# A change to a kernel

A Trainium2 kernel in Tile. Each change is traced through the code before it is run; then its result is given, and at the end why.

## The inputs

From the reference program:

~~~python
D_MODEL = 1024
BATCH = 1
SEQ = 1024
DEPTH = 1
DEC_BATCH = 8
DEC_SEQ = 8
PAST_LEN = 8192
PAGE_SIZE = 128
HEAD_DIM = 64
D_MIX = D_MODEL
D_A = D_MIX // 2
A_GROUPS = D_A // HEAD_DIM
CHUNK = 128
N_HEADS = (D_MIX - D_A) // HEAD_DIM
D_B = N_HEADS * HEAD_DIM
N_KV = 2
GQA = N_HEADS // N_KV
KV_COLS = N_KV * HEAD_DIM
CMP_BLOCK = 32
CMP_STRIDE = 16
CMP_RATIO = CMP_BLOCK // CMP_STRIDE
CMP_HIDDEN = 128
SLC_BLOCK = 64
TOP_N = 16
WINDOW = 512
ROPE_THETA = 10000.0
EPS = 1e-6
Q_BLOCK = 64
WIN_QBLOCK = 128
SCALE = HEAD_DIM ** -0.5
NEG = -1e30
FORCE = 1e9
D_IN = 3 * D_A + D_B + 6 * KV_COLS + 3 * N_HEADS + D_B
kernel_name = 'hymba_gmlp_nsa_decode_step'
_drawn_inputs = setup_inputs
def setup_inputs(seed: int = 0) -> dict:
    key = jax.random.key(seed)
    ks = jax.random.split(key, 17)
    n_pages = PAST_LEN // PAGE_SIZE
    n_used = DEC_BATCH * n_pages
    n_phys = n_used + max(1, n_used // 4)
    win_buf = min(WINDOW, PAST_LEN)
    def nrm(k, shape, scale):
        return jax.random.normal(k, shape, jnp.float32) * scale
    perm = jax.random.permutation(ks[4], n_phys)
    return {
        'x_prompt': nrm(ks[0], (BATCH, SEQ, D_MODEL), 1.0),
        'x_sample': nrm(ks[1], (DEC_BATCH, DEC_SEQ, D_MODEL), 1.0),
        'cache_kv': nrm(ks[2], (DEPTH, n_phys, PAGE_SIZE, 4, N_KV, HEAD_DIM), 1.0),
        'state_win': nrm(ks[3], (DEPTH, DEC_BATCH, win_buf, 2, N_KV, HEAD_DIM), 1.0),
        'page_table': perm[:n_used].reshape(DEC_BATCH, n_pages).astype(jnp.int32),
        'norm_g': 1.0 + nrm(ks[5], (DEPTH, D_MODEL), 0.02),
        'w_in': nrm(ks[6], (DEPTH, D_MODEL, D_IN), D_MODEL ** -0.5),
        'ln_g': 1.0 + nrm(ks[7], (DEPTH, D_A), 0.02),
        'ln_b': nrm(ks[8], (DEPTH, D_A), 0.02),
        'w_s': nrm(ks[9], (DEPTH, A_GROUPS, CHUNK, CHUNK), CHUNK ** -0.5),
        'b_s': 1.0 + nrm(ks[10], (DEPTH, A_GROUPS, CHUNK), 0.1),
        'cmp_pos': nrm(ks[11], (DEPTH, 2, CMP_BLOCK, HEAD_DIM), 0.1),
        'w_cmp1': nrm(ks[12], (DEPTH, 2, CMP_BLOCK * HEAD_DIM, CMP_HIDDEN), (CMP_BLOCK * HEAD_DIM) ** -0.5),
        'b_cmp1': nrm(ks[13], (DEPTH, 2, CMP_HIDDEN), 0.02),
        'w_cmp2': nrm(ks[14], (DEPTH, 2, CMP_HIDDEN, HEAD_DIM), CMP_HIDDEN ** -0.5),
        'w_out': nrm(ks[15], (DEPTH, D_MIX, D_MODEL), D_MIX ** -0.5),
        'final_g': 1.0 + nrm(ks[16], (D_MODEL,), 0.02),
    }
def setup_inputs(seed=0):
    import zlib
    import numpy as np
    out = dict(_drawn_inputs(seed))
    spreads = {}
    factors = {'cache_kv': 4.104,
     'ln_g': 2.831,
     'ln_b': 2.957,
     'cmp_pos': 5.563,
     'b_cmp1': 8.0,
     'final_g': 2.854}
    for name, (base, spread) in spreads.items():
        noise = np.random.default_rng([zlib.crc32(name.encode()), seed]).standard_normal(out[name].shape)
        drawn = base * np.exp(spread * noise) if base else spread * noise
        out[name] = __import__('jax').numpy.asarray(drawn.astype(out[name].dtype))
    for name, factor in factors.items():
        out[name] = (out[name] * factor).astype(out[name].dtype)
    return out
~~~

## The kernel

This version passes the check below. Parts that the changes do not touch are left out, as marked.

~~~python
from contextlib import ExitStack
import numpy as np
import concourse.bass as bass
import concourse.tile as tile
from concourse import mybir
from concourse.masks import make_identity
from concourse._compat import with_exitstack
F32 = mybir.dt.float32
F32R = mybir.dt.float32r
BF16 = mybir.dt.bfloat16
I32 = mybir.dt.int32
AF = mybir.ActivationFunctionType
ALU = mybir.AluOpType
AX = mybir.AxisListType
PSUM = bass.MemoryType.PSUM
DRAM = bass.MemoryType.DRAM
P = 128
SEQ = 1024
NS = 64
NB = 8
TD = 8
T = NS + SEQ
NT = 9
DM = 1024
KC = DM // P
DA = 512
HD = 64
PAST = 8192
EPS = 1e-6
NEG = -1e30
SCALE = 0.125
# ... lines 32 to 37 stand in the diff
    LAG = 0.1
    def __init__(self):
        self.t = {"PE": 0.0, "ACT": 0.0, "DVE": 0.0, "POOL": 0.0, "DMA": 0.0}
        self.busy = 0.0
        self.written, self.used, self.home, self.turn = {}, {}, {}, {}
# ... lines 43 to 45 left out
    def place(self, ap, pool, tag, bufs):
        k = self.turn.get((pool, tag), 0)
        self.turn[pool, tag] = k + 1
        home = self.home[self.name(ap)] = (pool, tag, k % bufs)
        self.used.setdefault(home, {})
    def free(self, pool, tag, bufs, ahead=0):
        return max(self.used.get((pool, tag, (self.turn.get((pool, tag), 0) + ahead) % bufs), {}).values(), default=0.0)
    def ready(self, ap):
        return self.written.get(self.name(ap), 0.0)
    def issue(self, eng, took, outs, ins, after=0.0):
# ... lines 56 to 66 left out
class Timed:
    def __init__(self, engine, name, clock):
        self.engine, self.label, self.clock, self.table = engine, name, clock, None
    def __getattr__(self, op):
        fn = getattr(self.engine, op)
# ... lines 72 to 85 left out
    def cost(self, op, out, ins, args, kw, outs):
# ... lines 87 to 100 left out
        if self.label == "ACT":
# ... lines 102 to 104 left out
            fn = args[2] if len(args) > 2 else None
# ... lines 106 to 111 left out
        self.pool, self.label, self.bufs, self.clock, self.count = pool, name, bufs, clock, {}
    def tile(self, shape, dtype, name, tag=None, bufs=None):
        kw = {k: v for k, v in (("tag", tag), ("bufs", bufs)) if v is not None}
        ap = self.pool.tile(shape, dtype, name=name, **kw)
        self.count[tag or name] = bufs or self.bufs
        self.clock.place(ap, self.label, tag or name, bufs or self.bufs)
        return ap
    def free(self, tag, ahead=0):
# ... lines 120 to 128 left out
):
    nc = tc.nc
    clock = Clock()
    V, A, G, TE, SY = (Timed(e, n, clock) for e, n in ((nc.vector, "DVE"), (nc.scalar, "ACT"), (nc.gpsimd, "POOL"),
                                                       (nc.tensor, "PE"), (nc.sync, "SP")))
    def pool(es, name, bufs=1, space=None, side=None):
        kw = {} if space is None else {"space": space}
        if side is not None:
            kw["side"] = side
        if space is not DRAM:
            kw["reuse_waits"] = "tile"
        return Pool(es.enter_context(tc.tile_pool(name=name, bufs=bufs, **kw)), name, bufs, clock)
# ... lines 141 to 144 left out
    dram = pool(ctx, "dram", 1, DRAM)
# ... lines 146 to 151 left out
    cp = pool(ctx, "cp")
    ident = cp.tile([P, P], F32, name="ident")
    make_identity(nc, ident)
    pers = pool(ctx, "pers")
    vn = pers.tile([P, NT, 256], F32, name="vn")
    gates = pers.tile([P, NT, 24], F32, name="gates")
    V.memset(gates[:, 0, :], 0.0)
# ... lines 159 to 165 stand in the diff
        pxT = pool(es, "pxT")
        puz = pool(es, "puz")
        pws = [pool(es, "pw0"), pool(es, "pw1")][::-1]
        praw = pool(es, "praw", 2)
        pk1 = pool(es, "pk1")
        ptmp = pool(es, "ptmp", 2)
        psA = pool(es, "psA", 4, PSUM)
        psT = pool(es, "psT", 4, PSUM)
        xh0 = pxT.tile([P, KC, NS + T], F32R, name="xh")
        xh = xh0[:, :, NS:]
        xl = pxT.tile([P, KC, T], F32R, name="xl")
        def rstd_of(ms):
            a, b, c = (ptmp.tile([P, NT], F32, name=f"rs{i}", tag=f"rs{i}", bufs=4)[:, :ms.shape[1]] for i in range(3))
            V.tensor_scalar(a, ms, EPS, None, op0=ALU.add)
# ... lines 180 to 182 left out
        def newton(a, b, c):
            V.tensor_tensor(b, c, c, op=ALU.mult)
            V.tensor_tensor(b, b, a, op=ALU.mult)
            V.tensor_scalar(b, b, -0.5, 1.5, op0=ALU.mult, op1=ALU.add)
            V.tensor_tensor(c, c, b, op=ALU.mult)
            return c
        def load_w(c0, n, perm=None):
# ... lines 190 to 193 left out
        def load_raw(c0, n, perm=None, low=(V, V)):
# ... lines 195 to 199 left out
            for half in range(2):
                raw = praw.tile([P, 4, 280], F32, name="wraw", tag="wraw")
# ... lines 202 to 214 left out
        def proj_tok(w, n, evac, tiles=(1, 2, 3, 4, 5, 6, 7, 8, 0)):
            wh, wl = w
            for t in tiles:
                c0, m = tok_cols(t)
# ... lines 219 to 234 left out
        with ExitStack() as es2:
            px = pool(es2, "px", 2)
# ... lines 237 to 244 left out
            X = {}
# ... lines 246 to 253 left out
            def square(t):
                n, (xt, cuts) = tok_cols(t)[1], X[t]
                sq = px.tile([P, DM], BF16, name="sq", tag="sq", bufs=1)
                for i, cs in enumerate(cuts):
                    A.activation(sq[:n, cs], xt[:n, cs], AF.Square, scale=1.0 / 32,
                                 accum_out=ss2 if i else ss[:n, t:t + 1])
            def root_a(t):
                rs = [ptmp.tile([P, NT], F32, name=f"rs{i}", tag=f"rs{i}", bufs=4)[:, :1] for i in range(3)]
# ... lines 262 to 265 left out
            def root_b(t):
                rs = X[t][2]
# ... lines 268 to 302 left out
            turn = (1, 2, 3, 4, 5, 6, 7, 8, 0)
            with tc.manual_schedule(engines={mybir.EngineType.PE, mybir.EngineType.Activation, mybir.EngineType.DVE}):
# ... lines 305 to 319 left out
                for i, t in enumerate(turn):
# ... lines 321 to 333 left out
                    if i == 1:
                        w_v0 = load_raw(C_V, 256, low=(G, G))
# ... lines 336 to 340 left out
            with tc.high_priority(-3000):
                onb = px.tile([P, 9], F32, name="onb", bufs=1)
                SY.dma_start(onb[:, 8:9], c_gather[:, 8:9])
                for q in range(4):
                    for m in range(4):
                        r0 = 32 * q + 8 * m
                        SY.dma_start(onb[r0:r0 + 8, 0:8],
                                     c_gather[32 * q:32 * q + 32, 0:8].rearrange("(n m) k -> m n k", m=4)[m])
                ptb = px.tile([P, P, 4], I32, name="ptb", tag="sq", bufs=1)
                SY.dma_start(ptb.rearrange("p a b -> p (a b)"),
# ... lines 351 to 364 stand in the diff
        late = pool(es, "late")
        aT = pk1.tile([P, 4, T], F32, name="aT")
        cosB = late.tile([P, NT, 64], F32, name="cosB")
        sinB = late.tile([P, NT, 64], F32, name="sinB")
# ... lines 369 to 374 left out
        SY.dma_start(lngB, ln_g[0:1, :].to_broadcast([P, 512]))
        SY.dma_start(lnbB, ln_b[0:1, :].to_broadcast([P, 512]))
# ... lines 377 to 381 left out
        for g in range(8):
            SY.dma_start(bsB[(g % 2) * 64:(g % 2) * 64 + 64, g // 2, :], b_s[0, g:g + 1, :].to_broadcast([64, P]))
        es3 = es.enter_context(ExitStack())
# ... lines 385 to 401 left out
        def ln_mix(t):
            c0, n = tok_cols(t)
# ... lines 404 to 496 left out
                st = ptmp.tile([P, 6], F32, name="st", tag="st")
# ... lines 498 to 507 left out
        for p_ in range(4):
# ... lines 509 to 529 left out
        def ev_q(i):
            def f(cb, t0, n, acc):
# ... lines 532 to 542 left out
                for j, x in ((0, q), (1, r)):
                    SY.dma_start(q_scr[j, :, g, t0:t0 + n], x)
                    if t0 == 0:
                        V.tensor_copy(qsT[:, j, g, :], x[:, 0:NS])
# ... lines 547 to 556 left out
        def ev_zb(i):
            def f(cb, t0, n, acc):
                s = puz.tile([P, 364], F32, name="uz", tag="uz", bufs=3)
                A.activation(s[:, :n], acc[:, :n], AF.Silu)
                SY.dma_start(b_scr[:, 2 * i + cb, t0:t0 + n], s[:, :n])
            return f
        w_zb1 = load_w(0, 256, perm=[(C_ZB + h * 256 + g * 64, 64) for g in (2, 3) for h in (0, 1)])
        proj_col(w_zb0, 2, ev_zb(0))
        proj_col(w_zb1, 2, ev_zb(1))
# ... lines 566 to 576 stand in the diff
    zlast = pers2.tile([P, 4, P], F32, name="zlast")
    def keys_T(kv_t, kt):
        pk = psP.tile([P, 4, P], F32, name="pk3", tag="p")
        for i in range(4):
            TE.transpose(pk[:, i, :], kv_t[:, i, 0:P], ident)
        A.copy(kt, pk.rearrange("p a t -> p (a t)"))
        return kt
    def probs_T(Pt, n, pT, copy=None):
        m = Pt.shape[1] // n
        pp_ = psP.tile([P, 4, P], F32, name="pp3", tag="p")
        for i in range(m):
            TE.transpose(pp_[:n, i, :], Pt[:, i * n:i * n + n], ident)
        (copy or V.tensor_copy)(pT[:n, :m], pp_[:n, :m])
        return [pT[:n, i, :] for i in range(m)]
    def weighted(o, pTs, vals, first, last):
        for i, pT in enumerate(pTs):
            for r in range(4):
                TE.matmul(o[r * 32:r * 32 + 32, :], pT[:, r * 32:r * 32 + 32],
                          vals[r // 2][i][:, (r % 2) * 64:(r % 2) * 64 + 64],
                          start=(first and i == 0), stop=(last and i == len(pTs) - 1), tile_position=(0, r * 32))
    with ExitStack() as es:
# ... lines 598 to 617 left out
        expm = c2.tile([P, P], F32, name="expm")
        rows = cache_kv.rearrange("l n t (c k) h d -> (l n t c) (k h d)", c=2)
# ... lines 620 to 673 left out
        for h in range(2):
            hs = slice(h * 64, h * 64 + 64)
# ... lines 676 to 710 left out
        def window(p_):
            st = st_w[:, p_]
            kvw = pt2.tile([P, 2, 4, 256], F32, name="kvw", tag="G", bufs=1)
            kvt, kts = [kvw[:, b2] for b2 in range(2)], []
# ... lines 715 to 720 left out
            for b2 in range(2):
                yield [kvw], [tp]
                kts.append(keys_T(kvt[b2], pat.tile([P, 512], F32, name="ktw", tag="WT", bufs=2)))
# ... lines 724 to 729 left out
            ps = psP.tile([P, 512], F32, name="psw", tag="p")
# ... lines 731 to 747 left out
            for k in range(2):
                A.activation(Sn[:, k * NS:k * NS + NS], Sn[:, k * NS:k * NS + NS], AF.Exp, bias=st[:, 2, k:k + 1],
                             accum_out=st[:, 1, k:k + 1])
# ... lines 751 to 761 left out
        def pair_tail(p_, G2, kcT, vc):
# ... lines 763 to 782 left out
            ps = psP.tile([P, 512], F32, name="ps", tag="p")
# ... lines 784 to 806 left out
            for cc in range(4):
                for r in range(4):
                    TE.matmul(po[r * 32:r * 32 + 32, :64], pcT[:, cc, r * 32:r * 32 + 32],
                              vc[r // 2][:, cc, (r % 2) * 64:(r % 2) * 64 + 64],
                              start=(cc == 0), stop=(cc == 3), tile_position=(0, r * 32))
            yield [po], []
            V.tensor_scalar(ocmp[:, p_, :], po[:, :64], gs[:, p_, 0:1], None, op0=ALU.mult)
        def selection():
            yield [imp], []
            scores = pt2.tile([P, 512], F32, name="scores", tag="pc", bufs=1)
            sc, sd, selb, m8 = (scores[:, i * 136:i * 136 + (136 if i < 3 else 16)] for i in range(4))
# ... lines 818 to 820 left out
            V.reduce_sum(sc[:, 1:127], imp[:, 5:509].rearrange("p (j a) -> p j a", a=4), axis=AX.X)
            V.tensor_tensor(sc[:, 1:127], sc[:, 1:127], imp[:, 4:508].rearrange("p (j a) -> p j a", a=4)[:, :, 0],
                            op=ALU.add)
            V.max(m8[:, 0:8], sc)
            V.match_replace(sd, m8[:, 0:8], sc, -3e38)
            V.max(m8[:, 8:16], sd)
            V.match_replace(sc, m8[:, 8:16], sd, -3e38)
            V.tensor_scalar(selb, sc, -1e37, NEG, op0=ALU.is_ge, op1=ALU.mult)
            for p_ in range(4):
# ... lines 830 to 842 stand in the diff
            Rt, U = {}, {}
            def load(n):
                R = Rt[n] = pr.tile([P, 4, 512], F32, name="R", tag="R")
                G.indirect_dma_start(R.rearrange("p j e -> p (j e)"), None, fours,
                                     bass.IndirectOffsetOnAxis(idx[:, n:n + 1], axis=0))
# ... lines 848 to 858 left out
            def product(qi, acc, kv_, j):
                Uv = U[qi, kv_].rearrange("p j (h b) n -> p j b h n", h=2)
                for db in range(2):
                    for r_ in range(2):
                        TE.matmul(acc[:, kv_], w1[:, 2 * kv_ + r_, 2 * j + db, :], Uv[:, j, db, :, r_:r_ + 128],
# ... lines 864 to 898 left out
                        G2 = pt2.tile([P, 2, 2, 512], F32, name="G", tag="G", bufs=1)
# ... lines 900 to 909 left out
        def prompt_attention():
# ... lines 911 to 923 left out
            def prep_split(Q):
                Q["qh"] = pq.tile([P, 8, P], F32R, name="qh", tag="qh", bufs=1)
                Q["ql"] = pqa.tile([P, 8, P], F32R, name="ql", tag="ql", bufs=1)
                for hf in range(2):
                    hs = slice(hf * 4, hf * 4 + 4)
                    A.copy(Q["qh"][:, hs], Q["qr"][:, hs])
                    V.tensor_tensor(Q["ql"][:, hs], Q["qr"][:, hs], Q["qh"][:, hs].bitcast(F32), op=ALU.subtract)
            class Cmp:
# ... lines 932 to 935 left out
                def scores(self, h):
# ... lines 937 to 940 left out
                    ps = psS.tile([P, 512], F32, name="psc", tag="s")
# ... lines 942 to 961 left out
                def turn(self, half):
                    if half == 0:
                        return
                    pp_ = psP.tile([P, 4, P], F32, name="ppc", tag="p")
# ... lines 966 to 978 left out
            class Att:
# ... lines 980 to 985 left out
                    self.st = pat.tile([P, 3, 2, 2], F32, name="st", tag="st", bufs=6)
# ... lines 987 to 989 left out
                def scores(self, h):
                    Q, br, st, chunks = self.Q, self.br, self.st, self.chunks
                    gh, Px, neg, masks = self.g * 2 + h, [], st[:, 0, h, 0:1], caus.rearrange("p a k -> p (a k)")
                    for ci, (x0, n) in enumerate(chunks):
                        ps = psS.tile([P, 512], F32, name="ps", tag="s")
# ... lines 995 to 1001 left out
                        if far or diag:
                            V.tensor_tensor_reduce(out=pe_[:, :n], in0=ps[:, :n],
                                                   in1=masks[:, :n] if far else masks[:, 640 - n:], op0=ALU.add, op1=ALU.max,
                                                   scale=1.0, scalar=-3e38, accum_out=m)
# ... lines 1006 to 1040 left out
                def turn(self, half):
                    for ci, h in self.units(half):
                        n = self.chunks[ci][1]
                        pp_ = psP.tile([P, 4, P], F32, name="ppp", tag="p")
                        for a in range(n // P):
                            TE.transpose(pp_[:, a, :], self.Ps[h][ci][:, a * P:(a + 1) * P], ident)
                        pT = pat.tile([P, 4, P], F32, name="pT", tag="PT", bufs=4)
# ... lines 1048 to 1069 left out
            steps = [(n, g, br) for n in range(8) for g, br in [(None, None)] + [(g, br) for g in range(4) for br in range(2)]]
# ... lines 1071 to 1126 left out
        with tc.manual_schedule(engines={mybir.EngineType.PE, mybir.EngineType.Activation, mybir.EngineType.DVE}):
# ... lines 1128 to 1132 left out
            while streams or later:
# ... lines 1134 to 1138 left out
                    need.pop("end", None)
                t = clock.t["PE"]
                at_ = {k: when(n) for k, n in need.items()}
                behind = sorted(streams, key=lambda k: did[k] / total[k])
                order_ = [k for k in ["end"] + behind if k in need and at_[k] <= t - (0.0 if k == "cmp" else 0.3)]
# ... lines 1144 to 1158 stand in the diff
        woh = pwo2.tile([P, KC, DM], F32R, name="woh")
        raws, wol = [], []
        zbs = c3.tile([P, 4, NS], F32, name="zbs")
        mts = c3.tile([P, KC, NS], F32, name="mts")
        zero = c3.tile([P, 24], F32, name="zero")
        G.memset(zero, 0.0)
        both = c3.tile([P, P], F32, name="both")
        for hf in range(2):
            V.tensor_tensor(both[:, hf * 64:hf * 64 + 64], ident[:, 0:64], ident[:, 64:P], op=ALU.add)
        todo = {}
        def at(step, fn):
            todo.setdefault(step, []).append(fn)
# ... lines 1171 to 1178 stand in the diff
            else:
                for h in range(2):
                    r0 = DA + h * 256 + (k - 4) * 64
                    SY.dma_start(raw[h * 64:h * 64 + 64], w_out[0, r0:r0 + 64, :])
# ... lines 1183 to 1189 stand in the diff
            (V if k % 2 else V).tensor_tensor(wol[k], raw, woh[:, k].bitcast(F32), op=ALU.subtract)
        def rsqrt(y, x, t):
            V.tensor_scalar(t.bitcast(I32), x.bitcast(I32), 1, None, op0=ALU.logical_shift_right)
            V.tensor_scalar(y.bitcast(I32), t.bitcast(I32), -1.0, float(0x5f3759df), op0=ALU.mult, op1=ALU.add)
            for three in (3.0, 12.0, 768.0):
                V.tensor_scalar(t, x, y, y, op0=ALU.mult, op1=ALU.mult)
                V.tensor_scalar(y, t, three, y, op0=ALU.subtract, op1=ALU.mult)
        class OutTile:
            def __init__(self, t):
# ... lines 1199 to 1205 stand in the diff
                self.mh = p3b.tile([P, 64 + KC * P], F32R, name="mh", tag="mh")[:, :KC * P].rearrange(
                    "p (k t) -> p k t", t=P)
                A.copy(self.mh, self.mt)
            def low(self):
                self.ml = p3b.tile([P, 64 + KC * P], F32R, name="ml", tag="ml")[:, :KC * P].rearrange(
                    "p (k t) -> p k t", t=P)
                V.tensor_tensor(self.ml, self.mt, self.mh.bitcast(F32), op=ALU.subtract)
# ... lines 1213 to 1215 left out
            def product(self, i):
                hf, i = divmod(i, 3 * KC)
                if i == 0:
                    self.acc = psC.tile([P, 512], F32, name="yacc", tag="a", bufs=2)
                k, c = divmod(i, 3)
                mm, ww = ((self.mh, woh[:, k]), (self.mh, wol[k]), (self.ml, woh[:, k]))[c]
                TE.matmul(self.acc, mm[:, k], ww[:, hf * 512:hf * 512 + 512], start=(i == 0),
                          stop=(i == 3 * KC - 1))
            def add(self, hf, acc):
                x = self.xt[:, hf * 512:hf * 512 + 512]
                V.tensor_tensor(x, x, acc, op=ALU.add)
            def square(self):
                junk = p3b.tile([P, DM], BF16, name="junk", tag="junk", bufs=1)
                self.ss = p3b.tile([P, 4], F32, name="ss3", tag="ss3")
                A.activation(junk, self.xt, AF.Square, accum_out=self.ss[:, 0:1])
            def root(self, total=None):
                ss = self.ss
                V.tensor_scalar(ss[:, 1:2], ss[:, 0:1] if total is None else total, 1.0 / DM, EPS, op0=ALU.mult,
                                op1=ALU.add)
# ... lines 1235 to 1240 left out
        class SampleTile(OutTile):
            def __init__(self):
                self.mt = mts
            def zero(self):
                self.wh = p3b.tile([P, 64 + KC * P], F32R, name="mhs", tag="mh")
                self.wl = p3b.tile([P, 64 + KC * P], F32R, name="mls", tag="ml")
                self.mh, self.ml = (w[:, 64:].rearrange("p (k t) -> p k t", t=P)[:, :, 0:64] for w in (self.wh, self.wl))
                for w in (self.wh, self.wl):
                    G.tensor_copy(w[:, 0:64], zero[:, 0:1].to_broadcast([P, 64]))
# ... lines 1250 to 1256 stand in the diff
                    SY.dma_start(self.xt[hs], x_sample.rearrange("b t d -> (b t) d")[:, cs])
                    SY.dma_start(self.fg[hs], final_g.rearrange("(o d) -> o d", o=1)[:, cs].to_broadcast([NS, 512]))
            def split(self, ks):
                A.copy(self.mh[:, ks], mts[:, ks])
                V.tensor_tensor(self.ml[:, ks], mts[:, ks], self.mh[:, ks].bitcast(F32), op=ALU.subtract)
            def product(self, i):
                if i == 0:
                    self.acc = psC.tile([P, 512], F32, name="yaccs", tag="a", bufs=2)
                j, k = divmod(i, 3 * KC // 2)
                c, k = divmod(k, KC // 2)
                k += j * KC // 2
                mm, ww = ((self.wh, woh[:, k]), (self.wh, wol[k]), (self.wl, woh[:, k]))[c]
                for hf in range(2):
                    c0 = k * P + 64 - hf * 64
                    TE.matmul(self.acc, mm[:, c0:c0 + P], ww[:, hf * 512:hf * 512 + 512],
                              start=(i == 0 and hf == 0), stop=(i == 3 * KC - 1 and hf == 1))
            def finish(self):
                xt, fg = self.xt, self.fg
                junk = p3b.tile([P, DM], BF16, name="junk", tag="junk", bufs=1)
                ss = p3b.tile([P, 4], F32, name="ss3", tag="ss3")
                rs = p3b.tile([P, 4], F32, name="rs3", tag="ss3")
                for i in range(2):
                    cs = slice(i * 256, i * 256 + 256)
                    V.tensor_tensor(xt[:, cs], xt[:, cs], self.acc[:, cs], op=ALU.add)
                    A.activation(junk[:, cs], xt[:, cs], AF.Square, scale=1.0 / 32, accum_out=ss[:, i:i + 1])
                tot = psP.tile([P, 512], F32, name="tot", tag="p")
                for i in range(2):
                    TE.matmul(tot[:, 0:1], both, ss[:, i:i + 1], start=(i == 0), stop=(i == 1))
                G.tensor_tensor(xt, xt, fg, op=ALU.mult)
                V.tensor_scalar(rs[:, 0:1], tot[:, 0:1], EPS, None, op0=ALU.add)
                V.reciprocal(rs[:, 1:2], rs[:, 0:1])
                A.activation(rs[:, 2:3], rs[:, 1:2], AF.Sqrt)
                V.tensor_scalar(rs[:, 1:2], rs[:, 0:1], rs[:, 2:3], rs[:, 2:3], op0=ALU.mult, op1=ALU.mult)
                V.tensor_scalar(rs[:, 3:4], rs[:, 1:2], 3.0, rs[:, 2:3], op0=ALU.subtract, op1=ALU.mult)
# ... lines 1291 to 1368 stand in the diff
            A.activation(st[:, 2, 0:17], st[:, 0, 0:17], AF.Exp, bias=st[:, 3, 0:1])
        def join_b(C):
            st, sw = C["st"], st_w[:, C["p"]]
            V.tensor_copy(st[:, 1, 16:17], sw[:, 1, 0:1])
            V.tensor_tensor(st[:, 0, 0:17], st[:, 1, 0:17], st[:, 2, 0:17], op=ALU.mult)
            V.reduce_sum(sw[:, 1, 0:1], st[:, 0, 0:17], axis=AX.X)
            V.tensor_scalar(sw[:, 1], sw[:, 1], 1.0, None, op0=ALU.max)
            V.reciprocal(sw[:, 0], sw[:, 1])
            V.tensor_tensor(sw[:, 0], sw[:, 0], gs[:, C["p"], 1:3], op=ALU.mult)
            V.tensor_scalar(st[:, 2, 0:17], st[:, 2, 0:17], sw[:, 0, 0:1], None, op0=ALU.mult)
        def join_b2(C):
            part, st = C["part"], C["st"]
            V.tensor_tensor(part, part, st[:, 2, 0:16].unsqueeze(2).to_broadcast([P, 16, 64]), op=ALU.mult)
        def join_b3(C):
            p_, st, part, sw = C["p"], C["st"], C["part"], st_w[:, C["p"]]
            oj = p3.tile([P, 64], F32, name="oj", tag="oj")
            V.reduce_sum(oj, part.rearrange("p s d -> p d s"), axis=AX.X)
            V.scalar_tensor_tensor(oj, part_w[:, p_, 0], st[:, 2, 16:17], oj, op0=ALU.mult, op1=ALU.add)
            V.scalar_tensor_tensor(oj, part_w[:, p_, 1], sw[:, 0, 1:2], oj, op0=ALU.mult, op1=ALU.add)
            V.tensor_tensor(oj, oj, ocmp[:, p_, :], op=ALU.add)
            C["oj"] = oj
        def join_c(C):
            p_ = C["p"]
            pt_ = psP.tile([P, 4, P], F32, name="ptf3", tag="p")
            for h in range(2):
                hs = slice(h * 64, h * 64 + 64)
                TE.matmul(pt_[hs, 0, :], C["oj"], ident, start=True, stop=True)
            for h in range(2):
                hs = slice(h * 64, h * 64 + 64)
                for b2 in range(2):
                    ts_ = slice((2 * p_ + b2) * TD, (2 * p_ + b2) * TD + TD)
# ... lines 1400 to 1406 stand in the diff
        prods += [(sample, i) for i in range(3 * KC // 2)]
        late = 3 * KC + 3 * KC // 2
        when = [first + q * (n_steps - first) // (len(prods) - late) if q < len(prods) - late else n_steps + 1
                for q in range(len(prods))]
# ... lines 1411 to 1417 stand in the diff
            at(b1_ + 1, lambda o=o: o.add(0, o.acc0))
            at(b2_ + 1, lambda o=o: o.add(1, o.acc))
            at(b2_ + 2, o.square)
            at(b2_ + 3, o.root)
            at(b2_ + 4, o.norm)
        at(n_steps - 1, sample.residual)
        at(when[prods.index((tiles[-1], 0))], sample.zero)
        at(when[prods.index((tiles[-1], 0))] + 1, lambda: sample.split(slice(0, KC // 2)))
        pos = [0]
        def products(step, share):
            due = [q for q in range(pos[0], len(prods)) if when[q] <= step]
            m = int(round(len(due) * share))
            for q in due[:m]:
                o, i = prods[q]
                o.product(i)
# ... lines 1433 to 1468 stand in the diff
                    if f == 7:
# ... lines 1470 to 1489 stand in the diff
            for fn in (join_b, join_b2, join_b3):
                fn(Cs[3])
            products(n_steps + 1, 0.8)
            join_c(Cs[3])
            products(n_steps + 1, 1.0)
            sample.split(slice(KC // 2, KC))
            table = p3b.tile([P, 1], F32, name="table3", bufs=1)
            V.memset(table, 1.0)
            A.activation(table, table, AF.Sqrt)
            for i in range(3 * KC // 2, 3 * KC):
                sample.product(i)
            for i in sorted(todo):
                for fn in todo[i]:
                    fn()
            sample.finish()
_INS = ['x_prompt', 'x_sample', 'cache_kv', 'state_win', 'page_table', 'norm_g', 'w_in', 'ln_g', 'ln_b',
# ... lines 1506 to 1539 left out
def kernel(**inputs):
# ... lines 1541 to 1546 left out
    for name, a in given.items():
        arrays[f"in_{name}_dram"] = a
        args.append(nc.dram_tensor(f"in_{name}_dram", a.shape, mybir.dt.from_np(a.dtype), kind="ExternalInput").ap())
    for i, (shape, dtype) in enumerate(_OUTS):
        dt = mybir.dt.from_np(np.dtype(dtype))
        args.append(nc.dram_tensor(f"out_{i}_dram", shape, dt, kind="ExternalOutput").ap())
# ... lines 1553 to 1556 left out
~~~

## The check

Each version is built for the chip and then run in the instruction-level simulator with its race detector on. The run must end, and the outputs must be finite and agree with the reference within bounds. A version can fail by a data race, a semaphore race, a deadlock, NaN or inf, wrong values, a read of memory that it has not written, or a refusal by the build. The simulator fills memory that was never written with NaN and refuses most reads of bytes that still belong to an earlier tile. Tile gives a tile its slot at its first write; tiles of one tag take their slots in the order in which the code first writes them, while other ready work may be reordered; a deadlock over slots is found when the kernel is built.

## Change 1, to the kernel above

~~~diff
--- before.py
+++ after.py
@@ -32,6 +32,7 @@
 C_U, C_V, C_ZA, C_Q, C_KV, C_G, C_ZB = 0, 512, 1024, 1536, 2048, 2816, 2840
 D_IN = 3352
 TGRP = [(0, 364), (364, 362), (726, 362)]
+BY_POOL = ((1, 0), (0, 2), (0, 3))
 def tok_cols(t):
     return (0, NS) if t == 0 else (NS + P * (t - 1), P)
 class Clock:
@@ -159,7 +160,7 @@
     qsT = pers.tile([P, 2, 4, NS], F32, name="qsT")
     idx = pers.tile([P, P], I32, name="idx")
     pgt = pers.tile([NB, 64], I32, name="pgt")
-    idx3 = pers.tile([P, 64, 3], I32, name="idx3")
+    idx3 = pers.tile([P, 3, 16, 4], I32, name="idx3")
     gs = pers.tile([P, 4, 3], F32, name="gs")
     ks_nat = pers.tile([NS, 256], F32, name="ks_nat")
     with ExitStack() as es:
@@ -351,14 +352,28 @@
                              page_table.rearrange("(o b) n -> o (b n)", o=1).to_broadcast([P, NB * 64]))
                 ptf = px.tile([P, P, 4], F32, name="ptf", bufs=1)
                 V.tensor_copy(ptf, ptb)
-                pg = px.tile([P, P], F32, name="pg", bufs=1)
+                pg = px.tile([P, P], F32, name="pg", bufs=2)
                 V.tensor_scalar(pg, ptf[:, :, 0], onb[:, 0:1], None, op0=ALU.mult)
                 for i in range(1, 4):
                     V.scalar_tensor_tensor(pg, ptf[:, :, i], onb[:, i:i + 1], pg, op0=ALU.mult, op1=ALU.add)
-                for m, c in ((0, 3), (1, 6), (2, 7)):
-                    V.tensor_scalar(idx3[:, :, m].rearrange("p (a e) -> p a e", e=16),
-                                    ptf.rearrange("p (a b e) i -> p a b e i", b=2, e=16)[:, :, c // 4, :, c % 4],
-                                    256.0, onb[:, 8:9], op0=ALU.mult, op1=ALU.add)
+                one = px.tile([P, 32], F32, name="one", bufs=1)
+                SY.dma_start(one, c_sumg)
+                hot = px.tile([P, 8], F32, name="hot", bufs=1)
+                V.reduce_sum(hot[:, 0:4], one.rearrange("p (i k) -> p i k", k=8), axis=AX.X)
+                V.tensor_scalar(hot[:, 4:5], onb[:, 8:9], 4.0, -3.0, op0=ALU.mult, op1=ALU.add)
+                for k in range(1, 4):
+                    V.scalar_tensor_tensor(hot[:, 4:5], hot[:, k:k + 1], -256.0 * k, hot[:, 4:5], op0=ALU.mult, op1=ALU.add)
+                for j in range(1, 4):
+                    V.tensor_scalar(hot[:, 4 + j:5 + j], hot[:, 4:5], 2.0 * j, None, op0=ALU.add)
+                pg3 = px.tile([P, P], F32, name="pg3", tag="pg", bufs=2)
+                V.tensor_scalar(pg3, ptf[:, :, 0], hot[:, 0:1], None, op0=ALU.mult)
+                for i in range(1, 4):
+                    V.scalar_tensor_tensor(pg3, ptf[:, :, i], hot[:, i:i + 1], pg3, op0=ALU.mult, op1=ALU.add)
+                for m, (b2, e) in enumerate(BY_POOL):
+                    for j in range(4):
+                        V.tensor_scalar(idx3[:, m, :, j].rearrange("p (a e) -> p a e", e=4),
+                                        pg3.rearrange("p (a b e r) -> p a b e r", b=2, e=4, r=4)[:, :, b2, :, e],
+                                        256.0, hot[:, 4 + j:5 + j], op0=ALU.mult, op1=ALU.add)
                 row4 = px.tile([P, 1], F32, name="row4", bufs=1)
                 V.tensor_scalar(row4, onb[:, 4:5], 0.125, None, op0=ALU.mult)
                 V.tensor_scalar(idx, pg, 32.0, row4, op0=ALU.mult, op1=ALU.add)
@@ -566,11 +581,12 @@
     pers2 = pool(ctx, "pers2")
     ocmp = pers2.tile([P, 4, 64], F32, name="ocmp")
     qb = pers2.tile([P, 2, NB, 64], F32, name="qb")
-    biasb = qsT.rearrange("p i g n -> p (i g n)").rearrange("p (h a j) -> p h a j", h=2, a=4)
-    psC = pool(ctx, "psC", 1, PSUM)
-    psS = pool(ctx, "psS", 2, PSUM)
-    psO = pool(ctx, "psO", 1, PSUM)
-    psP = pool(ctx, "psP", 3, PSUM)
+    biasb = qsT.rearrange("p i g n -> p (i g n)").rearrange("p (a j) -> p a j", a=4)
+    es2 = ExitStack()
+    psC = pool(es2, "psC", 1, PSUM)
+    psS = pool(es2, "psS", 2, PSUM)
+    psO = pool(es2, "psO", 1, PSUM)
+    psP = pool(es2, "psP", 3, PSUM)
     knT = pers2.tile([P, 2, NS], F32, name="knT")
     part_w = pers2.tile([P, 4, 2, 64], F32, name="part_w")
     st_w = pers2.tile([P, 4, 3, 2], F32, name="st_w")
@@ -830,13 +846,8 @@
                 yield [scores], [(psC, "a", 0)]
                 pb_ = psC.tile([P, 512], F32, name="pb3", tag="a", bufs=2)
                 rs = slice(32 * p_, 32 * p_ + 32)
-                for h in range(2):
-                    for k in range(4):
-                        par, b2 = divmod(k, 2)
-                        TE.matmul(pb_[32 * k:32 * k + 32, h * 64:h * 64 + 64], expm[rs, b2 * 64 + h * 32:b2 * 64 + h * 32 + 32],
-                                  selb[rs, :P].rearrange("p (e c k) -> p c e k", c=2, k=8)[:, par],
-                                  start=True, stop=True, tile_position=(32 * p_, 32 * k))
-                (A.copy if p_ % 2 else V.tensor_copy)(biasb[:, :, p_, :], pb_[:, :P].rearrange("p (h j) -> p h j", h=2))
+                TE.matmul(pb_[:, :P], expm[rs], selb[rs, :P], start=True, stop=True)
+                (A.copy if p_ % 2 else V.tensor_copy)(biasb[:, p_, :], pb_[:, :P])
         quarters = [(b, i) for b in range(NB) for i in range(4)]
         later = []
         def sample_compress():
@@ -1144,15 +1155,20 @@
                 k = order_[0] if order_ else min(at_, key=at_.get)
                 clock.t["PE"] = max(t, at_[k])
                 advance(k)
+    es2.close()
     with ExitStack() as es:
+        psC = pool(es, "psC3", 1, PSUM)
+        psK = pool(es, "psK", 1, PSUM)
+        psO = pool(es, "psO3", 1, PSUM)
+        psP = pool(es, "psP3", 1, PSUM)
         pwo = pool(es, "pwo")
         pwo1 = pool(es, "pwo1")
         p3 = pool(es, "p3", 2)
         p3b = pool(es, "p3b", 2)
         c3 = pool(es, "c3")
-        pkv = [pool(es, "pkv0", 4)]
+        pkv = [pool(es, "pkv0", 5)]
         pbig = [pool(es, "pbig0")]
-        pkv.append(pool(es, "pkv1", 8))
+        pkv.append(pool(es, "pkv1", 11))
         pwo2 = pool(es, "pwo2", side="right")
         pbig.append(pool(es, "pbig1", side="right"))
         fgB = p3b.tile([P, DM], F32, name="fgB", bufs=1)
@@ -1171,8 +1187,15 @@
         def big(name):
             pbig.reverse()
             return pbig[0].tile([P, DM], F32, name=name, tag="big")
+        turn = [0]
+        def fetched(shape, name):
+            turn[0] += 1
+            return pkv[(turn[0] - 1) % 16 < 11].tile(shape, F32, name=name, tag="kv")
         def wo_load(k):
-            raw = pwo.tile([P, DM], F32, name="wor", tag="wo", bufs=KC)
+            if k < KC - 1:
+                raw = pwo.tile([P, DM], F32, name="wor", tag="wo", bufs=KC - 1)
+            else:
+                raw = fetched([P, DM], "wor7")
             raws.append(raw)
             if k < 4:
                 SY.dma_start(raw, w_out[0, k * P:(k + 1) * P, :])
@@ -1183,7 +1206,7 @@
         def wo_split(k):
             raw = raws[k]
             if k:
-                wol.append(pwo.tile([P, DM], F32R, name="wol", tag="wo", bufs=KC))
+                wol.append(pwo.tile([P, DM], F32R, name="wol", tag="wo", bufs=KC - 1))
             else:
                 wol.append(pwo1.tile([P, DM], F32R, name="wol0"))
             (A.copy if k % 2 else V.tensor_copy)(woh[:, k], raw)
@@ -1199,7 +1222,7 @@
                 self.t = t
             def load(self):
                 c0 = NS + (self.t - 1) * P
-                self.mt = p3b.tile([P, KC, P], F32, name="mt", tag="mt", bufs=1)
+                self.mt = fetched([P, KC, P], "mt")
                 SY.dma_start(self.mt[:, 0:4], a_scr[:, :, c0:c0 + P])
                 SY.dma_start(self.mt[:, 4:8], b_scr[:, :, c0:c0 + P])
             def high(self):
@@ -1250,7 +1273,7 @@
                     G.tensor_copy(w[:, 64:].rearrange("p (k t) -> p k t", t=P)[:, :, 64:P],
                                   zero[:, None, 0:1].to_broadcast([P, KC, 64]))
             def residual(self):
-                xf = pkv[1].tile([P, 2, 512], F32, name="xf", tag="kv")
+                xf = fetched([P, 2, 512], "xf")
                 self.xt, self.fg = xf[:, 0], xf[:, 1]
                 for hf in range(2):
                     hs, cs = slice(hf * 64, hf * 64 + 64), slice(hf * 512, hf * 512 + 512)
@@ -1291,78 +1314,87 @@
                 V.tensor_scalar(xt, xt, rs[:, 3:4], -0.5, op0=ALU.mult, op1=ALU.mult)
                 SY.dma_start(y_sample.rearrange("b t (h c) -> h (b t) c", h=2), xt)
         steps = [(p_, e) for p_ in range(4) for e in range(8)]
-        taken = []
         def load(p_, e):
             tiles = []
             for b2 in range(2):
-                b = 2 * p_ + b2
-                kv_t = pkv[len(taken) % 12 >= 4].tile([P, 4, 256], F32, name="kv", tag="kv")
-                taken.append(b)
-                c0, n = e * 4, 3 - b2
-                _, pages = nc.values_load_multi_w_load_instructions(
-                    pgt[b:b + 1, c0:c0 + n], engines=[mybir.EngineType.SP], min_val=0,
-                    max_val=cache_kv.shape[1] - 1,
-                    skip_runtime_bounds_check_because="page_table holds indices of physical pages")
-                for i in range(n):
-                    SY.dma_start(kv_t[:, i, :], cache_kv[0, bass.DynSlice(pages[i], 1), :, 2:4]
-                                 .rearrange("o t c h d -> (o t) (c h d)"))
-                for i in range(n, 4):
-                    m = 0 if b2 == 0 else i - 1
-                    G.indirect_dma_start(kv_t[:, i, :], None, rows,
-                                         bass.IndirectOffsetOnAxis(idx3[:, p_ * 16 + e, m:m + 1], axis=0))
+                b, c0 = 2 * p_ + b2, e * 4
+                kv_t = fetched([P, 4, 256], "kv")
+                if (b2, e % 4) in BY_POOL:
+                    for j in range(4):
+                        k = p_ * 4 + e // 4
+                        G.indirect_dma_start(kv_t[:, j, :], None, rows, bass.IndirectOffsetOnAxis(
+                            idx3[:, BY_POOL.index((b2, e % 4)), k, j:j + 1], axis=0))
+                else:
+                    _, pages = nc.values_load_multi_w_load_instructions(
+                        pgt[b:b + 1, c0:c0 + 4], engines=[mybir.EngineType.SP], min_val=0,
+                        max_val=cache_kv.shape[1] - 1,
+                        skip_runtime_bounds_check_because="page_table holds indices of physical pages")
+                    for i in range(4):
+                        SY.dma_start(kv_t[32 * i:32 * i + 32], cache_kv[0, bass.DynSlice(pages[i], 1), :, 2:4]
+                                     .rearrange("o (s j) c h d -> (o s) j (c h d)", j=4))
                 tiles.append(kv_t)
             return tiles
         Cs = [{"p": p_} for p_ in range(4)]
+        qr3 = p3.tile([P, 4, NB, 32], F32, name="qr3", bufs=1)
+        def queries():
+            for a in range(4):
+                for c in range(4):
+                    h, e = c // 2, (A.copy, G.tensor_copy, A.copy, V.tensor_copy)[c]
+                    e(qr3[32 * a:32 * a + 32, c], qb[32 * c:32 * c + 32, 1, :, 32 * h:32 * h + 32])
+        ktb = [vn.rearrange("p t e -> p (t e)")[:, x:x + 1024].rearrange("p (c r k) -> p c r k", r=2, k=P)
+               for x in (0, 1024)]
         def start_pair(C):
             C["part"] = p3.tile([P, 16, 64], F32, name="part", tag="part", bufs=1)
             C["st"] = p3.tile([P, 4, 18], F32, name="st3", tag="st3")
-            C["sh"] = p3.tile([P, 2, 3, 8], F32, name="sh3", tag="sh3")
-        def step_a(C, e, kts):
-            p_, Sx, sh = C["p"], [], C["sh"]
-            ps = [psS.tile([P, 512], F32, name="pss", tag="s") for h in range(2)]
-            for k in range(4):
-                for h in range(2):
-                    hs = slice(h * 64, h * 64 + 64)
-                    TE.matmul(ps[h][32 * k:32 * k + 32, :], qb[hs, 1, 2 * p_ + k % 2, h * 32:h * 32 + 32], kts[k][hs, :],
-                              start=True, stop=True, tile_position=(h * 64, 32 * k))
-            for h in range(2):
+        def step_k(kvt):
+            for k, kv_t in enumerate(kvt):
+                r, b2 = divmod(k, 2)
+                V.transpose(ktb[b2].rearrange("p c r (s j) -> p r j c s", j=4)[:, r],
+                            kv_t[:, :, 0:P].rearrange("p j (c d) -> p j c d", d=32))
+        def step_a(C, e):
+            p_, st, Sx = C["p"], C["st"], []
+            ps = psK.tile([P, 4, 512], F32, name="pss", tag="s")
+            for dh in range(2):
+                for a in range(4):
+                    for r in range(4):
+                        b2, h = divmod(r, 2)
+                        sl = slice(32 * a, 32 * a + 32)
+                        TE.matmul(ps[32 * r:32 * r + 32, a, 0:256], qr3[sl, 2 * h + dh, 2 * p_ + b2, :],
+                                  ktb[b2][sl, 2 * h + dh].rearrange("p r k -> p (r k)"), start=(dh == 0), stop=(dh == 1),
+                                  tile_position=(32 * a, 32 * r))
+            for r in range(2):
+                x = 2 * e + r
                 Sx.append(p3.tile([P, 512], F32, name="Sx", tag="S"))
                 V.tensor_tensor_reduce(
-                    out=Sx[h].rearrange("p (a k) -> p a k", k=64), in0=ps[h].rearrange("p (a k) -> p a k", k=64),
-                    in1=biasb[:, h, p_, e * 8:e * 8 + 8].unsqueeze(2).to_broadcast([P, 8, 64]),
-                    op0=ALU.add, op1=ALU.max, scale=1.0, scalar=-3e38, accum_out=sh[:, h, 0, e:e + 1])
-                V.tensor_scalar(sh[:, h, 2, e:e + 1], sh[:, h, 0, e:e + 1], -1.0, None, op0=ALU.mult)
+                    out=Sx[r].rearrange("p (a i k) -> p a i k", a=4, k=64),
+                    in0=ps[:, :, r * P:r * P + P].rearrange("p a (i k) -> p a i k", k=64),
+                    in1=biasb[:, p_, x * 8:x * 8 + 8].rearrange("p (a i) -> p a i", i=2).unsqueeze(3)
+                    .to_broadcast([P, 4, 2, 64]),
+                    op0=ALU.add, op1=ALU.max, scale=1.0, scalar=-3e38, accum_out=st[:, 0, x:x + 1])
+                V.tensor_scalar(st[:, 2, x:x + 1], st[:, 0, x:x + 1], -1.0, None, op0=ALU.mult)
             return Sx
         def exps(C, e, Sx):
-            sh = C["sh"]
-            for h in range(2):
-                A.activation(Sx[h], Sx[h], AF.Exp, bias=sh[:, h, 2, e:e + 1], accum_out=sh[:, h, 1, e:e + 1])
+            st = C["st"]
+            for r in range(2):
+                x = 2 * e + r
+                A.activation(Sx[r], Sx[r], AF.Exp, bias=st[:, 2, x:x + 1], accum_out=st[:, 1, x:x + 1])
         def step_b(Sx):
-            return [probs_T(Sx[h], P, p3.tile([P, 4, P], F32, name="pT3", tag="pT3", bufs=3), A.copy) for h in range(2)]
+            pT = p3.tile([P, 4, P], F32, name="pT3", tag="pT3", bufs=3)
+            pp_ = psP.tile([P, 4, P], F32, name="pp3", tag="p")
+            for j in range(4):
+                TE.transpose(pp_[:, j, :], Sx.rearrange("p (n j) -> p j n", j=4)[:, j], ident)
+            A.copy(pT, pp_)
+            return [pT[:, j, :] for j in range(4)]
         def step_c(C, e, pTs, kvt):
-            for par in range(2):
-                x = 2 * e + par
+            for r in range(2):
+                x = 2 * e + r
+                vals = [[kvt[2 * r + b2][:, j, P:2 * P] for j in range(4)] for b2 in range(2)]
                 if x % 8 == 0:
                     C["o"] = psO.tile([P, 512], F32, name="o3", tag="o")
-                o = C["o"][:, (x % 8) * 64:(x % 8) * 64 + 64]
-                for i in range(4):
-                    for r in range(4):
-                        b2, h = divmod(r, 2)
-                        k = 2 * par + b2
-                        TE.matmul(o[r * 32:r * 32 + 32, :], pTs[h][i][:, 32 * k:32 * k + 32],
-                                  kvt[k][:, i, P + h * 64:P + h * 64 + 64], start=(i == 0), stop=(i == 3),
-                                  tile_position=(0, r * 32))
+                weighted(C["o"][:, (x % 8) * 64:(x % 8) * 64 + 64], pTs[r], vals, True, True)
             if e % 4 == 3:
                 V.tensor_copy(C["part"][:, 2 * e - 6:2 * e + 2], C["o"].rearrange("p (s d) -> p s d", d=64))
-        def by_rows(C):
-            for h in range(2):
-                for k in range(4):
-                    par, b2 = divmod(k, 2)
-                    r = 2 * b2 + h
-                    A.copy(C["st"][32 * r:32 * r + 32, 0:2, 0:16].rearrange("p i (e c) -> p i c e", c=2)[:, :, par],
-                           C["sh"][32 * k:32 * k + 32, h, 0:2, :])
         def join_a(C):
-            by_rows(C)
             st, sw = C["st"], st_w[:, C["p"]]
             V.tensor_copy(st[:, 0, 16:17], sw[:, 0, 0:1])
             V.tensor_reduce(st[:, 3, 0:1], st[:, 0, 0:17], axis=AX.X, op=ALU.max, negate=True)
@@ -1400,7 +1432,7 @@
                     r_ = b2 * 64 + h * 32
                     V.tensor_tensor(mts[hs, 4:8, ts_], pt_[hs, 0, r_:r_ + 32].rearrange("p (g t) -> p g t", t=TD),
                                     zbs[hs, :, ts_], op=ALU.mult)
-        n_steps, ahead, first = len(steps), 2, 1
+        n_steps, ahead, first = len(steps), 3, 1
         tiles = [OutTile(t) for t in range(1, NT)]
         sample = SampleTile()
         prods = [(o, i) for o in tiles for i in range(6 * KC)]
@@ -1411,7 +1443,7 @@
         for o, t in zip(tiles, range(len(tiles))):
             b0, b1_, b2_ = (when[prods.index((o, i))] for i in (0, 23, 47))
             if t:
-                at(b0 - 3, o.load)
+                at(b0 - 4, o.load)
             at(max(b0 - 2, 0), o.high)
             at(max(b0 - 1, 0), o.low)
             at(max(b0 - 1, 0), o.residual)
@@ -1433,36 +1465,36 @@
                 if i == 3 * KC - 1 and o is not sample:
                     o.acc0 = o.acc
             pos[0] += m
-        def step_k(i, k):
-            return keys_T(kvs_[i][k], p3.tile([P, 512], F32, name="kt3", tag="kt3", bufs=4))
         def load2(i):
             p_, e = steps[i]
             return load(p_, 2 * e) + load(p_, 2 * e + 1)
-        kvs_, ca, cb = {}, {}, {}
-        kvs_[0] = load2(0)
+        kvs_, cb = {}, {}
+        for i in range(2):
+            kvs_[i] = load2(i)
         for k in range(KC):
             wo_load(k)
         for i, ks in enumerate(((2, 3, 4), (5, 6, 7))):
             for k in ks:
                 at(i, lambda k=k: wo_split(k))
-        for i in range(1, ahead):
-            kvs_[i] = load2(i)
         for o in tiles[:1]:
             o.load()
+        for i in range(2, ahead):
+            kvs_[i] = load2(i)
         at(1, lambda: SY.dma_start(b_scr[:, :, NS + order[-1] * P:NS + order[-1] * P + P], zlast))
         at(1, lambda: SY.dma_start(zbs, b_scr[:, :, 0:NS]))
         at(1, lambda: SY.dma_start(mts[:, 0:4, :], a_scr[:, :, 0:NS]))
         at(1, lambda: SY.dma_start(fgB, final_g.rearrange("(o d) -> o d", o=1).to_broadcast([P, DM])))
         with tc.manual_schedule(engines={mybir.EngineType.PE, mybir.EngineType.Activation, mybir.EngineType.DVE}):
+            queries()
+            step_k(kvs_[0])
             for k in range(2):
                 wo_split(k)
-            kts = [step_k(0, k) for k in range(4)]
             for i in range(n_steps + 1):
                 if i < n_steps:
                     p_, e = steps[i]
                     if e == 0:
                         start_pair(Cs[p_])
-                    Sx = step_a(Cs[p_], e, kts)
+                    Sx = step_a(Cs[p_], e)
                 if i:
                     q_, f = steps[i - 1]
                     step_c(Cs[q_], f, cb.pop(i - 1), kvs_.pop(i - 1))
@@ -1470,20 +1502,22 @@
                         join_a(Cs[q_])
                         if q_ < 3:
                             for k, fn in enumerate((join_b, join_b2, join_b3)):
-                                at(i + 1 + k, lambda q_=q_, fn=fn: fn(Cs[q_]))
-                            at(i + 5, lambda q_=q_: join_c(Cs[q_]))
+                                at(i + k, lambda q_=q_, fn=fn: fn(Cs[q_]))
+                            at(i + 3, lambda q_=q_: join_c(Cs[q_]))
                 if i + ahead < n_steps:
                     kvs_[i + ahead] = load2(i + ahead)
-                products(i, 0.25)
                 if i < n_steps:
                     exps(Cs[p_], e, Sx)
-                if i + 1 < n_steps:
-                    kts = [step_k(i + 1, k) for k in range(4)]
                 products(i, 0.4)
                 if i < n_steps:
-                    cb[i] = step_b(Sx)
+                    cb[i] = [step_b(Sx[0])]
+                products(i, 0.4)
+                if i < n_steps:
+                    cb[i].append(step_b(Sx[1]))
                 for fn in todo.pop(i, []):
                     fn()
+                if i + 1 < n_steps:
+                    step_k(kvs_[i + 1])
                 products(i, 1.0)
             for fn in todo.pop(n_steps + 1, []):
                 fn()
~~~

### Trace

**Step 1, hunks in order.**
- `BY_POOL` is new: three (b2, e%4) pairs.
- `idx3` becomes [P,3,16,4], still 768 bytes per partition.
- In the `px` block, `pg` gets two slots, `one`, `hot` and `pg3` are added, and `idx3` is filled from `pg3`.
- `biasb` becomes a (4,128) view of `qsT`. The four PSUM pools move into `es2`.
- `selection` does one matmul of M=128 per `p_`.
- `es2.close()` precedes new pools psC3, psK, psO3 and psP3. `pkv` grows from 4+8 to 5+11.
- `fetched` is a ring over both `pkv` pools for kv, `wor7`, `mt` and `xf`. Tag "wo" drops from 8 to 7.
- `load`, `queries`, `ktb` (over `vn`), `step_k`, `step_a`, `exps`, `step_b`, `step_c` and the joins change.
- `ahead` goes from 2 to 3, `o.load` moves to `b0 - 4`, and the main loop is reordered.

**Step 2, gather indices.** `rows` has row number page·256 + 2t + 1 for the wanted half. Partition p used to be token t, so `onb[:, 8:9]` is 2p+1. The new layout needs partition 32i+s to hold page i, token 4s+j, which is row page·256 + 8s + 2j + 1. `hot[:,4:5]` is 4(2p+1)−3 = 8p+1, and subtracting 256k where `hot[:,k]` is one leaves 8s+1. Adding 2j agrees.
This needs `hot[:,0:4]` to be one-hot in p//32. The contents of `c_sumg` are left out, and its 32 columns as 4 by 8 fit a per-quadrant sum over g.
For `pg3`, q = 32a + 16·b2 + 4e + r picks page 4q+p//32. `[:, :, b2, :, e]` fixes r to e%4 and leaves (p_, e//4), which is `k = p_ * 4 + e // 4`. The values are integers far below 2^24, so fp32 is exact.

**Step 3, direct loads.** The source `"o (s j) c h d -> (o s) j (c h d)"` gives [32,4,256], and so does `kv_t[32 * i:32 * i + 32]`. All four i are written, and all four j on the gather path. No part of a kv tile stays unwritten, and both paths put token 4s+j in the same place.

**Step 4, key transpose.** The output `ktb[b2]...[:, r]` is [P, j4, c4, s32] and the input is [P, j4, c4, d32]. The Trainium skill states that the Vector transpose works in independent 32×32 blocks, SBUF to SBUF. Hence `ktb[b2][32a+d, c, r, 4s+j]` = key(page a, token 4s+j, channel 32c+d). The two views of `vn` use 2048 of its 2304 floats. Each trip covers both b2 and both r, so step_a reads no unwritten float. Later uses of `vn` are not printed. `step_k(i+1)` comes after `step_a(i)` in the code, so Tile orders the overwrite.

**Step 5, score matmuls.** `qr3[32a.., c]` copies `qb[32c.., 1, :, 32h..]` for all 16 pairs; c=2h+dh matches channel 64h+32dh. Are different row tiles writing one bank? Row tile a writes only `ps[..., a, ...]`, one 2 KiB bank each. For r=0..3 the output quadrants differ, so dh=0's start clears its own quadrant only, and dh=1 adds in the same row tile, bank and quadrant. Accumulation holds. `queries` uses SBUF operands only, so its GpSimd copy is legal.

**Step 6, bias and softmax.** `expm[rs]` yields rows b2·64+h·32+…, i.e. quadrant r=2·b2+h, the same quadrants as the `ps` rows. Columns x·8..x·8+7 are (a,i), two 64-token blocks per page, and `Sx` column 128a+64i+k agrees. The last trip, e=7, r=1, gives x=15 and columns 120..127, inside 128.
The matmul drops `tile_position`; at p_=3 its K=32 operand starts at partition 96, a legal row start. How the builder infers the position is not printed. Row tiles p_ and p_+2 share a slot, but the copy between them releases it.
The `in0` shape [4,2,64] merges to two steps; `in1` likewise is [1,8],[0,64]. `st[:,0..2,x]` is written for x=0..15 before `join_a`, and column 16 there.

**Step 7, probabilities and values.** Column 4n+j with n=32a+s goes to partition n, exactly the kv partition. `vals[b2][j]` takes `kvt[2r+b2]`, matching load2's order. `weighted` finishes each 64-column group before the next start in that bank, so cleared bits do no harm.

**Step 8, PSUM.** psC3 has 2 banks through `bufs=2`, psK 4, psO3 1 and psP3 1, eight in all. With one psP slot, `step_b(Sx[0])` ends with `A.copy` before the second `pp3`, and `join_c` is read out by V before the next trip. No PE instruction waits on a later reader.

**Step 9, the ring of 16.** kvs0 and kvs1 take turns 0–7, `wor7` 8, the first mt 9, kvs2 10–13. Trip 0 loads kvs3 at 14–17; turn 16 can take mt0's slot, freed by `low` in trip 0, turn 17 needs one of kvs0, freed by step_c in trip 1, and kvs3 is transposed at the end of trip 2. Trip 1: kvs4 at 18–21 takes slots of kvs0 and `wor7`, freed in trip 1, and is wanted in trip 3; mt at 22 needs one of kvs1, freed in trip 2, while `high` is in trip 3. Trip 2: turns 23–25 need the rest of kvs1, freed in trip 2, and turn 26 needs kvs2[0], freed in trip 3; they are wanted in trip 4. Trip 5: kvs8 at 35–38 and mt at 39, the latter needing 23, freed in trip 6, with `high` in trip 7. The last load2 is in trip 28, and xf follows in trip 31. No cycle.

**Step 10, wo tag.** raws 0–6 fill seven slots; wol[k] takes raws[k−1]'s slot, last read by split k−1. In trip 1, products up to q=11 need k≤3, split by trip 0. This holds.

**Step 11, joins.** At i=8 `join_a` queues join_b for trip 8, popped later in that trip; join_b3 is in trip 10. The new `part` is first written at i=12, so its single slot is free by then.

**Step 12, the earlier `o.load`.** For t=2, b0=1+48·31//360=5, so the load moves to trip 1, ahead of the `zlast` store in that list. That would matter only if `order[-1]` were 1. `order` is left out; an ascending order ends at 7, whose load is in trip 25.

**Step 13, SBUF bytes.** cp 512, pers 14736 and pers2 9824 make 25072. pwo and pwo1 are 32768, p3 19520, p3b 23588, c3 3680, pkv 65536, pbig 8192, pwo2 32768: 186052. The total is 211124 against about 208 KiB, about 1,700 spare for padding and unseen tiles. It fits on the printed lines, narrowly.

**Step 14, weighing.** No certain fault was found. The remaining risks are the tight space, the inferred tile position at partition 96, and the unseen `order` and `c_sumg`. The riskiest new access is the matmul read of `ktb` inside `vn`, closed by `step_k`'s write of every c, r, j and s. The forecast is a pass.

Verdict before the run: it passes the check (chance of passing: 75 in 100).

### Result

The version passed the check. It also gave the right result on a Trainium2 chip.

## Why change 1 passed

A near version deadlocked:

~~~text
DeadlockException: Deadlock detected!
Tile xo_12805 (needed by I-12806, InstDMACopy from kernel.py::85) is waiting for a slot of tag 'big' of pool 'pbig0' (bufs=1); all of that tag's slots are held by xo_11466.
Tile kv_10631 (needed by I-10641, InstDMACopy from kernel.py::85) is waiting for a slot of tag 'kv' (without tag= or offset=, a tile's tag is its name) of pool 'pkv1' (bufs=11); all of that tag's slots are held by kv_10475, kv_10489, kv_10502, kv_10516, kv_10530, kv_10543, kv_10557, kv_10570, kv_10604, kv_10618, wor7_10601.
[cut]
~~~

From that version to this one (the hunks that bear on the fault; 2 others are left out):

~~~diff
--- before.py
+++ after.py
@@ -1188,9 +1188,13 @@
             pbig.reverse()
             return pbig[0].tile([P, DM], F32, name=name, tag="big")
+        turn = [0]
+        def fetched(shape, name):
+            turn[0] += 1
+            return pkv[(turn[0] - 1) % 16 < 11].tile(shape, F32, name=name, tag="kv")
         def wo_load(k):
             if k < KC - 1:
                 raw = pwo.tile([P, DM], F32, name="wor", tag="wo", bufs=KC - 1)
             else:
-                raw = pkv[1].tile([P, DM], F32, name="wor7", tag="kv")
+                raw = fetched([P, DM], "wor7")
             raws.append(raw)
             if k < 4:
@@ -1219,5 +1223,5 @@
             def load(self):
                 c0 = NS + (self.t - 1) * P
-                self.mt = pkv[1].tile([P, KC, P], F32, name="mt", tag="kv")
+                self.mt = fetched([P, KC, P], "mt")
                 SY.dma_start(self.mt[:, 0:4], a_scr[:, :, c0:c0 + P])
                 SY.dma_start(self.mt[:, 4:8], b_scr[:, :, c0:c0 + P])
@@ -1311,11 +1315,9 @@
                 SY.dma_start(y_sample.rearrange("b t (h c) -> h (b t) c", h=2), xt)
         steps = [(p_, e) for p_ in range(4) for e in range(8)]
-        taken = []
         def load(p_, e):
             tiles = []
             for b2 in range(2):
                 b, c0 = 2 * p_ + b2, e * 4
-                kv_t = pkv[len(taken) % 16 < 11].tile([P, 4, 256], F32, name="kv", tag="kv")
-                taken.append(b)
+                kv_t = fetched([P, 4, 256], "kv")
                 if (b2, e % 4) in BY_POOL:
                     for j in range(4):
@@ -1475,8 +1477,8 @@
             for k in ks:
                 at(i, lambda k=k: wo_split(k))
+        for o in tiles[:1]:
+            o.load()
         for i in range(2, ahead):
             kvs_[i] = load2(i)
-        for o in tiles[:1]:
-            o.load()
         at(1, lambda: SY.dma_start(b_scr[:, :, NS + order[-1] * P:NS + order[-1] * P + P], zlast))
         at(1, lambda: SY.dma_start(zbs, b_scr[:, :, 0:NS]))
~~~

The easiest place to break is the start. Trip 0 runs `o.high` for the first output tile (`max(b0 - 2, 0)` is 0), so its `mt` must arrive before `step_c` of trip 1 frees any tile of `kvs_[0]`.

Here `fetched` puts every user on one 16-turn ring: kvs0 and kvs1 take turns 0–7, `wor7` 8, `mt` 9, kvs2 10–13. `(turn[0] - 1) % 16 < 11` gives turns 0–10 to pkv1's 11 slots and 11–13 to pkv0, so nothing waits before the loop.

The near version counted only kv tiles and pinned `wor7` and `mt` to pkv1. Eight kv tiles, `wor7` and two of kvs2 filled it, exactly the ten kv and `wor7_10601` in the message. The third kvs2 tile, `kv_10631`, waited for a slot. It is (b2, e%4) = (0, 1), a `SY.dma_start` load. `mt` came behind it, on the same queue and in the same tag. Trip 0's `high` therefore waited for `mt`, and the release in trip 1 came after `high` in the manual order. That chain is read from the code; the `xo` wait is likely downstream, as the message is cut.

The deciding rule, from the checker's statement and the message, is that tiles of one tag are first written in code order and wait for a free slot.

The trace in hindsight. The forecast was right. Step 9 decided it: turns 0–13 and the later reuse recount correctly. It never named `high` in trip 0 as the reader that makes the start critical, and step 14 ranked the `ktb` read as riskier.

Step 6 is false in "and column 16 there": row 1's column 16, `st[:, 1, 16:17]`, is written in `join_b`, not `join_a`.

Step 13's bytes recount to 211124. Steps 2, 6, 12 and 13 leaned on unseen `c_sumg`, position inference at partition 96, `order` and padding. The pass settles these for this build and input, and the chip run agreed.

To carry over. When several kinds of tile share a pool's tag and pools are chosen by a counter, count every user in first-write order, and check that a tile needed before the first release is not queued behind one that waits for that release.
